# A change to a kernel

A Trainium2 kernel in raw Bass. Each change is traced through the code before it is run; then its result is given, and at the end why.

## The inputs

From the reference program:

~~~python
D_MODEL = 1024
BATCH = 1
SEQ = 256
DEPTH = 2
N_META = 16
EXPAND = 2
D_INNER = EXPAND * D_MODEL
BLOCK = 128
ROPE_THETA = 10000.0
EPS = 1e-6
NEG_INF = -1e30
MLA_HEADS = 8
MLA_Q_RANK = 384
MLA_KV_RANK = 256
MLA_NOPE = 128
MLA_ROPE = 64
MLA_QK = MLA_NOPE + MLA_ROPE
MLA_V = 128
MLA_WIDTH = MLA_HEADS * MLA_V
SWA_HEADS = 8
SWA_KV_HEADS = 2
SWA_REP = SWA_HEADS // SWA_KV_HEADS
SWA_HEAD_DIM = 128
SWA_WINDOW = 128
SWA_WIDTH = SWA_HEADS * SWA_HEAD_DIM
SWA_KV_WIDTH = SWA_KV_HEADS * SWA_HEAD_DIM
LRU_WIDTH = D_INNER
LRU_BLOCKS = 16
LRU_BLOCK_DIM = LRU_WIDTH // LRU_BLOCKS
LRU_C = 8.0
CONV_WIDTH = 4
CONV_PAD_LEFT = 2
CONV_PAD_RIGHT = 1
EVEN_SPLITS = (MLA_Q_RANK, MLA_KV_RANK, MLA_ROPE, SWA_WIDTH, SWA_KV_WIDTH, SWA_KV_WIDTH, D_INNER)
EVEN_IN = MLA_Q_RANK + MLA_KV_RANK + MLA_ROPE + SWA_WIDTH + 2 * SWA_KV_WIDTH + D_INNER
ODD_SPLITS = (LRU_WIDTH, D_INNER)
ODD_IN = LRU_WIDTH + D_INNER
N_EVEN = (DEPTH + 1) // 2
N_ODD = DEPTH // 2
CHUNK = 64
def setup_inputs(seed=0):
    out = dict(first_inputs(seed))
    for name, value in second_inputs(seed + 1).items():
        if name != "x":
            out[name + "_2"] = value
    return out
def setup_inputs(seed=0):
    import zlib
    import numpy as np
    out = dict(_drawn_inputs(seed))
    spreads = {}
    factors = {'norm_g': 7.154,
     'mla_g_q_lat': 8.0,
     'mla_g_kv_lat': 8.0,
     'mla_g_qn': 8.0,
     'mla_g_kn': 8.0,
     'swa_g_qn': 8.0,
     'swa_g_kn': 8.0,
     'swa_sink': 8.0,
     'lru_b_a': 64.0,
     'lru_b_x': 62.419,
     'lb_logits_2': 200.0,
     'hgrn_norm_2': 200.0,
     'lru_conv_b': 8.0,
     'ffn1_norm_2': 8.0,
     'ffn1_w_gate_2': 7.73,
     'ffn1_w_up_2': 7.203,
     'ffn1_w_down_2': 7.214,
     'mix_norm_2': 36.601,
     'pool_w_2': 5.001,
     'pool_scale_2': 51.553,
     'w_pool_proj_2': 4.983,
     'ffn2_norm_2': 8.0,
     'ffn2_w_gate_2': 7.696,
     'ffn2_w_up_2': 7.245,
     'ffn2_w_down_2': 7.247,
     'w_hgrn_proj_2': 3.05}
    for name, (base, spread) in spreads.items():
        noise = np.random.default_rng([zlib.crc32(name.encode()), seed]).standard_normal(out[name].shape)
        drawn = base * np.exp(spread * noise) if base else spread * noise
        out[name] = jnp.asarray(drawn.astype(out[name].dtype))
    for name, factor in factors.items():
        out[name] = (out[name] * factor).astype(out[name].dtype)
    return out
~~~

## The kernel

This version passes the check below. Parts that the changes do not touch are left out, as marked.

~~~python
from contextlib import ExitStack, contextmanager
import numpy as np
import concourse.bass as bass
from concourse import mybir
F32 = mybir.dt.float32
F32R = mybir.dt.float32r
U32 = mybir.dt.uint32
ALU = mybir.AluOpType
ACT = mybir.ActivationFunctionType
AX_X = mybir.AxisListType.X
P = 128
D = 1024
DC = D // P
# ... lines 14 to 16 left out
T2 = SEQ
EPS = 1e-6
LAYERS = 2
NEVER = -1e30
RING = 6
RAW = 3
LEAD = 4
# ... lines 24 to 26 left out
FFN_SLABS = 3 * FF
HEADS = 4
HD = HEADS * T2
LEVELS = (1, 2, 4, 8, 16, 32, 64, 128)
M_F, M_I, M_Q, M_U, M_OG, M_G, M_PW, M_MIX = 0, 4, 8, 12, 16, 20, 32, 37
MIX_SLABS = M_MIX + 2 * DC
LAYER_SLABS = 2 * FFN_SLABS + MIX_SLABS + 1
POOL_PAD = 16
MIX_TILES = 28
# ... lines 36 to 54 left out
C2 = 211
C_F1, C_MX, C_F2, C_PS, C_HN, C_LAYER = 0, 8, 16, 24, 28, 32
# ... lines 57 to 59 left out
    def at(self, k):
        return Slab(self.turn + (self.slot + k) // RING, (self.slot + k) % RING)
# ... lines 62 to 64 left out
class Count:
    def __init__(self, eng, sem):
        self.eng, self.sem, self.base, self.k = eng, sem, 0, 0
    def up(self, ins):
        ins.then_inc(self.sem, 1)
        self.k += 1
    def wait(self):
        self.eng.wait_ge(self.sem, self.base + self.k)
    def step(self, ins):
        self.up(ins)
        self.wait()
    @contextmanager
    def loop(self, i, trips, per):
        start = self.base + self.k
        self.base, self.k = start + i * per, 0
        yield
        assert self.k == per, f"{self.k} in a turn, not {per}"
        self.base, self.k = start + trips * per, 0
def f32(ap):
    return ap.bitcast(F32)
def program(nc, stream, x0, cols, rope, mats, band, levels, inv_count, out):
    slabs = stream.shape[0]
    ncols = cols.shape[1]
    with ExitStack() as ctx:
        def sb(name, shape, dt=F32):
            return ctx.enter_context(nc.sbuf_tensor(name, shape, dt))
        def sem(name):
            return ctx.enter_context(nc.semaphore(name))
        PS = ctx.enter_context(nc.psum_tensor("PS", [P, 8, 512], F32))
# ... lines 94 to 97 left out
        zf = sb("zf", [P, DC, T1])
        YH = sb("YH", [P, 16, T1], F32R)
        YL = sb("YL", [P, 16, T1], F32R)
# ... lines 101 to 107 left out
        C = sb("C", [P, ncols])
        ones = sb("ones", [P, P])
        warm = sb("warm", [P, 2])
        lb = sb("lb", [P, 12, LAYERS, HEADS])
        sp = sb("sp", [P, 4, 32])
# ... lines 113 to 120 stand in the diff
        taken = [0]
        def part(*dims):
            n = int(np.prod(dims))
            ap = work[:, taken[0]:taken[0] + n]
            taken[0] += n
            assert taken[0] <= work.shape[1], taken[0]
            if len(dims) == 2:
                return ap.rearrange("p (a b) -> p a b", a=dims[0])
            if len(dims) == 3:
                return ap.rearrange("p (a b c) -> p a b c", a=dims[0], b=dims[1])
            return ap
# ... lines 132 to 145 left out
        SB = [zflat[:, b * 3 * (T1 + 1):(b + 1) * 3 * (T1 + 1)].rearrange("p (a k) -> p a k", a=3) for b in range(2)]
# ... lines 147 to 150 left out
        XC = part(2, 4, T1)
        LA, LW, LI = part(2, 8, T1), part(2, 8, T1), part(2, 8, T1)
        GR, GS = part(2, 4, T2), part(4, T2)
        ptmp = part(T1)
        HS = zf[:, 0:2, :]
# ... lines 156 to 162 stand in the diff
        og = part(HD)
        gt = part(16, T2)
        u, wa, wb = (part(4, POOL_PAD + T2) for _ in range(3))
        rsb, rsc = part(T2), part(2)
        nH, nL = YH[:, DC:2 * DC, :], YL[:, DC:2 * DC, :]
        dH, dL = YH[:, 0:4, 0:T2], YL[:, 0:4, 0:T2]
        pH, pL = YH[:, 4:8, 0:T2], YL[:, 4:8, 0:T2]
        M = fz
        landed = [sem(f"landed{i}") for i in range(RAW)]
        hi_ready, lo_ready, w_used = sem("hi_ready"), sem("lo_ready"), sem("w_used")
        x_loaded, p_loaded, c_loaded, x_ready = sem("x_loaded"), sem("p_loaded"), sem("c_loaded"), sem("x_ready")
        consts, warm_ready = sem("consts"), sem("warm_ready")
# ... lines 175 to 179 left out
        dve_step, act_step, pool_step = sem("dve_step"), sem("act_step"), sem("pool_step")
        lb_d, lb_a = sem("lb_d"), sem("lb_a")
        tile_out, v_out = sem("tile_out"), sem("v_out")
# ... lines 183 to 191 left out
        sp_d, sp_a = sem("sp_d"), sem("sp_a")
        xcd_ready, xcp_ready, xhi_ready, xlo_ready, pre_done = sem("xcd_ready"), sem("xcp_ready"), sem("xhi_ready"), sem("xlo_ready"), sem("pre_done")
# ... lines 194 to 204 stand in the diff
        sums_ready = sem("sums_ready")
        xhi_done, xlo_done, xsq_ready, xss_ready = sem("xhi_done"), sem("xlo_done"), sem("xsq_ready"), sem("xss_ready")
# ... lines 207 to 214 left out
        def layer_slab(lay, k):
            return Slab(lay * LAYER_TURNS + TURN2, SLOT2).at(k)
        K_FFN = (0, FFN_SLABS + MIX_SLABS)
# ... lines 218 to 248 left out
        def _(sp):
            sp.dma_start(X[:], x0).then_inc(x_loaded, 16)
            sp.dma_start(ident[:], mats[:, 2, :]).then_inc(p_loaded, 16)
            sp.dma_start(C[:], cols).then_inc(p_loaded, 16)
# ... lines 253 to 261 left out
            for c in range(DC):
                sp.wait_ge(out_ready, c + 1)
                sp.dma_start(out[:, c, :], zf[:, c, 0:T2]).then_inc(stored, 16)
            sp.wait_ge(stored, 16 * DC)
        @block.gpsimd
        def _(pool):
            step = Count(pool, pool_step)
            pool.memset(ones[:], 1.0).then_inc(consts, 1)
            pool.memset(warm[:], 1.0).then_inc(warm_ready, 1)
# ... lines 271 to 278 stand in the diff
            step.step(pool.memset(U[:], 0.0))
# ... lines 280 to 296 left out
            def low_in(g, r):
                n, a = 4 * g + r, r % 2
                pool.wait_ge(xhi_ready, n + 1)
                pool.tensor_tensor(hL[:, a, :], XC[:, g % 2, r, :], f32(hH[:, a, :]), ALU.subtract).then_inc(xlo_ready, 1)
# ... lines 301 to 321 left out
            step.up(pool.memset(wa[:], 0.0))
            step.step(pool.memset(wb[:], 0.0))
            pool.memset(u[:], 0.0).then_inc(u2_clear, 1)
# ... lines 325 to 331 stand in the diff
                step.step(pool.tensor_tensor(wa[:, 2:4, B0:], wb[:, 2:4, B0:], wb[:, 2:4, B0 - 4:-4], ALU.add))
                step.step(pool.tensor_tensor(wb[:, 3, B0:], wa[:, 3, B0:], wa[:, 3, B0 - 8:-8], ALU.add))
                for g in range(4):
                    w = (wa, wb)[g % 2]
                    step.up(pool.tensor_tensor(w[:, g, B0:], w[:, g, B0:], inv[:, g, :], ALU.mult))
                step.wait()
                for g in range(4):
                    w = (wa, wb)[g % 2]
                    last = pool.tensor_tensor(wa[:, g, B0:], w[:, g, B0:], u[:, g, B0:], ALU.subtract)
                last.then_inc(d_ready, 1)
        def tree(buf, m):
            v = buf[:, :].rearrange("p (b two m) -> p b two m", two=2, m=m)
# ... lines 344 to 349 stand in the diff
            else:
                eng.wait_ge(xcp_ready, 2 * g + r - 1)
        @block.scalar
        def _(act):
            step = Count(act, act_step)
            def split(s):
                act.wait_ge(landed[s.slot % RAW], (s.turn * (RING // RAW) + s.slot // RAW + 1) * 16)
                if not (isinstance(s.turn, int) and s.turn == 0):
                    act.wait_ge(w_used, s.n - RING + 1)
                act.activation(w_hi[:, s.slot, :], raw[:, s.slot % RAW, :], ACT.Copy).then_inc(hi_ready, 1)
            def norm(v, xr, T, xo):
                for c in range(DC):
                    if xr is not None:
                        act.wait_ge(x_ready, xr + c // 2 + 1)
                    act.activation(zf[:, c, 0:T], X[:, c, xo:xo + T], ACT.Square).then_inc(sq_ready, 1)
# ... lines 365 to 371 left out
            def norm_hi(v, T):
                for c in range(DC):
                    act.wait_ge(zf_ready, v * DC + c + 1)
                    act.activation(zH[:, c, 0:T], zf[:, c, 0:T], ACT.Copy).then_inc(zhi_ready, 1)
            def enter(xr, col, last=False):
                def square(j):
                    act.wait_ge(x_ready, xr + j + 1)
                    act.activation(zf[:, 2 * j:2 * j + 2, 0:T2], X[:, 2 * j:2 * j + 2, XO:], ACT.Square).then_inc(xsq_ready, 1)
                def high(c):
                    act.wait_ge(x_ready, xr + c // 2 + 1)
                    act.activation(zH[:, c, 0:T2], X[:, c, XO:], ACT.Copy, scale=C[:, bass.ds(col + c, 1)]).then_inc(xhi_done, 1)
                for j in range(4):
                    if j == 3 or last:
                        square(j)
                    if not last:
                        high(2 * j)
                        high(2 * j + 1)
                    if j < 3 and not last:
                        square(j)
# ... lines 391 to 397 left out
            def ffn(base, f0, e):
                def turn(g, f, b, d):
# ... lines 400 to 404 left out
                    act.activation(sg[:, b, :], sg[:, b, :], ACT.Silu).then_inc(sg_ready, 1)
# ... lines 406 to 408 left out
                    act.activation(hH[:, b, 0:T2], hf[:, b, :], ACT.Copy).then_inc(hhi_ready, 1)
# ... lines 410 to 416 left out
            def mixer(lay, e):
                base = layer_slab(lay, K_MIX)
# ... lines 419 to 486 stand in the diff
                    for k in range(2):
                        later(M_OG + 2 * j + k)
                    if j == 5:
# ... lines 490 to 515 stand in the diff
                        split(base.at(mix_o(m - 1) + LEAD))
                    act.wait_ge(mf_ready, lay * DC + m + 1)
                    act.activation(hH[:, m % 2, 0:T2], hf[:, m % 2, :], ACT.Copy).then_inc(mhi_ready, 1)
                split(base.at(mix_o(DC - 1) + LEAD))
            def job(s, jobs, at=None):
                split(s.at(LEAD))
                act.wait_ge(w_used, s.n + 1)
                for j, dst, rows, width in jobs:
                    act.activation(dst, PS[0:rows, 4 + j % 4, 0:width], ACT.Copy).then_inc(job_out, 1)
# ... lines 525 to 549 left out
            def even_layer():
# ... lines 551 to 587 left out
                def exps(n):
                    b, kind = n % 2, n // NH
                    if kind == 0 and n >= 2:
                        act.wait_ge(t_done, n - 1)
                    for t, (_, m) in enumerate(ROWS):
                        act.wait_ge(nb_ready, 3 * n + t + 1)
                        src = PS[0:m, t, 0:T1] if kind == 0 else SB[b][0:m, t, :]
                        dst = SB[b][0:m, t, 0:T1] if kind == 0 else SB[b][0:m, t, :]
                        act.activation(dst, src, ACT.Exp, bias=stat[0:m, b, 1, t:t + 1], scale=qscale[0:m, n, t:t + 1] if kind == 0 else 1.0,
                                       accum_out=stat[0:m, b, 2, t:t + 1]).then_inc(e_done, 1)
# ... lines 598 to 625 left out
            def odd_layer():
# ... lines 627 to 637 left out
                def gates(g, r, s):
# ... lines 639 to 641 left out
                    for q in range(4):
# ... lines 643 to 648 left out
                        bias = (C_BX if q % 2 else C_BA) + 16 * d + n
                        dst = (LI if q % 2 else LW)[:, g % 2, 2 * r + d, :]
# ... lines 651 to 668 left out
                for g in range(GROUPS):
                    for p in range(2):
                        for a in range(2):
# ... lines 672 to 674 left out
                            act.wait_ge(w_used, s.n + 1)
                            if g:
                                act.wait_ge(gp_ready, 4 * (g - 1) + r + 1)
                            act.activation(GS[:, r, :], PS[:, 4 + j_gate(g, r) % 4, 0:T2], ACT.Sigmoid).then_inc(job_out, 1)
# ... lines 679 to 710 left out
            even_layer()
# ... lines 712 to 718 stand in the diff
                mixer(lay, lay * 3 + 1)
                enter(lay * 12 + XR2 + 4, lay * C_LAYER + C2 + C_F2)
                ffn(layer_slab(lay, K_FFN[1]), lay * 2 * FF + FF, lay * 3 + 2)
                split(layer_slab(lay, LAYER_SLABS - 1 + LEAD))
            enter(LAYERS * 12 + XR2 - 4, None, last=True)
            root(LAYERS * 3)
        @block.vector
        def _(dve):
            step = Count(dve, dve_step)
            def split(s):
                dve.wait_ge(hi_ready, highs(s))
                dve.tensor_tensor(w_lo[:, s.slot, :], raw[:, s.slot % RAW, :], f32(w_hi[:, s.slot, :]),
                                  ALU.subtract).then_inc(lo_ready, 1)
            def split_both(s):
                dve.wait_ge(landed[s.slot % RAW], (s.turn * (RING // RAW) + s.slot // RAW + 1) * 16)
                dve.wait_ge(w_used, s.n - RING + 1)
                step.step(dve.tensor_copy(w_hi[:, s.slot, :], raw[:, s.slot % RAW, :]))
                dve.tensor_tensor(w_lo[:, s.slot, :], raw[:, s.slot % RAW, :], f32(w_hi[:, s.slot, :]),
                                  ALU.subtract).then_inc(lo_ready, 1)
            def norm(v, xr, T, xo, col):
                dve.wait_ge(ssq_ready, v + 1)
                w, n = tiles(T)
                dve.tensor_scalar(rs[0:w, 0:n], PS[0:w, 6, 0:n], 1.0 / D, EPS, ALU.mult, ALU.add).then_inc(ms_ready, 1)
# ... lines 742 to 749 left out
                def low(c):
                    dve.wait_ge(zhi_ready, v * DC + c + 1)
                    dve.tensor_tensor(zL[:, c, 0:T], zf[:, c, 0:T], f32(zH[:, c, 0:T]), ALU.subtract).then_inc(zlo_ready, 1)
# ... lines 753 to 774 left out
            def enter(e, n, s, scale, col):
                def low(c):
                    dve.wait_ge(xhi_done, e * DC + c + 1)
                    dve.scalar_tensor_tensor(zL[:, c, 0:T2], X[:, c, XO:], C[:, bass.ds(col + c, 1)], f32(zH[:, c, 0:T2]),
                                             ALU.mult, ALU.subtract).then_inc(xlo_done, 1)
                residual(n, s, scale, 0)
                residual(n, s, scale, 1)
                low(0)
                low(1)
                residual(n, s, scale, 2)
                low(2)
                low(3)
                residual(n, s, scale, 3)
                low(4)
                low(5)
                fold(e)
                low(6)
                low(7)
# ... lines 793 to 798 left out
            def ffn(base, f0, e):
                def turn(g, f, b, d):
# ... lines 801 to 804 left out
                    dve.wait_ge(w_used, g.n + 1)
                    dve.tensor_tensor(sg[:, b, :], PS[:, 4 + b, 0:T2], rsb, ALU.mult).then_inc(ga_ready, 1)
                    dve.wait_ge(w_used, g.n + 2)
# ... lines 808 to 814 left out
                    dve.tensor_tensor(hL[:, b, 0:T2], hf[:, b, :], f32(hH[:, b, 0:T2]), ALU.subtract).then_inc(hlo_ready, 1)
                for f in range(2):
                    turn(base.at(ffn_g(f)), f0 + f, f, f > 0)
                with dve.Fori(0, FF // 2 - 1) as i:
                    for b in range(2):
# ... lines 820 to 827 stand in the diff
                    dve.scalar_tensor_tensor(zf[:, c, 0:T2], X[:, c, XO:], C[:, bass.ds(col + c, 1)], rsb,
                                             ALU.mult, ALU.mult).then_inc(zf_ready, 1)
                def low(c):
                    v = (lay + 2) * DC + c + 1
                    dve.wait_ge(zhi_ready, v)
                    dve.tensor_tensor(nL[:, c, 0:T2], zf[:, c, 0:T2], f32(nH[:, c, 0:T2]), ALU.subtract).then_inc(zlo_ready, 1)
# ... lines 834 to 836 left out
                for h in range(4):
                    dve.wait_ge(w_used, base.at(h).n + 1)
                    dve.tensor_tensor(heads(fz, h), PS[:, 4 + h, 0:T2], rsb, ALU.mult).then_inc(f_out, 1)
# ... lines 840 to 851 left out
                dve.wait_ge(fsig_ready, lay + 1)
                dve.scalar_tensor_tensor(Lg[:], fz[:], 0.0, Lg[:], ALU.min, ALU.subtract).then_inc(logsig_ready, 1)
                dve.wait_ge(logsig_ready, lay + 1)
                split(base.at(6 + LEAD))
                for h in range(4):
# ... lines 857 to 883 stand in the diff
                        factors(j, m)
# ... lines 885 to 893 left out
                    if j < 7:
                        dve.wait_ge(ps_ready, lay * 8 + j + 1)
                        sl, _ = tree(Sf, m)
# ... lines 897 to 899 left out
                        dve.tensor_tensor(pr, pr, pl[:, :, m - 1:m].to_broadcast([P, B, m]), ALU.add).then_inc(ps_ready, 1)
                    split(base.at(M_OG + 2 * j + 1 + LEAD))
                    if j == 6:
                        dve.wait_ge(dhi_ready, lay + 1)
                        dve.tensor_tensor(dL[:], wa[:, :, POOL_PAD:], f32(dH[:]), ALU.subtract).then_inc(dlo_ready, 1)
# ... lines 905 to 946 stand in the diff
                split(base.at(mix_o(DC - 1) + LEAD))
            lam = C[:, C_LAM:C_LAM + 32]
            def first_parts():
# ... lines 950 to 953 left out
                dve.tensor_tensor(lb[:, 0, 1], LB[:, 1], lb[:, 11, 0], ALU.subtract).then_inc(lb_d, 1)
            def middle_parts():
# ... lines 956 to 978 left out
                dve.tensor_scalar(lb[:, 6], lb[:, 9], 1e-18, None, ALU.max).then_inc(lb_d, 1)
# ... lines 980 to 986 left out
            def even_layer():
# ... lines 988 to 1029 left out
                def finish(i):
# ... lines 1031 to 1039 left out
                    else:
                        if kind not in KEYS:
                            step.wait()
# ... lines 1043 to 1048 left out
                            step.step(dve.tensor_tensor(ROT[:, b], ROT[:, b], XG[:, b], ALU.add))
                            last = dve.tensor_tensor(KS[:], ROT[:, b], UR, ALU.mult)
# ... lines 1051 to 1057 stand in the diff
                        unit(i)
                    if 0 < i <= len(UNITS):
# ... lines 1060 to 1062 left out
                dve.tensor_scalar(qscale[:, NH:], qscale[:, NH:], 1.0 / 128, EPS, ALU.mult, ALU.add).then_inc(qms_ready, 1)
# ... lines 1064 to 1204 left out
            for k in range(FIRST, LEAD):
                split(Slab(0, k))
# ... lines 1207 to 1218 stand in the diff
                residual(LAYERS * 3 + 1, layer_slab(LAYERS, -1), 0.5, j)
            fold(LAYERS * 3)
            root(LAYERS * 3)
# ... lines 1222 to 1226 left out
        def _(pe):
            def mm3(to, s, k, xh, xl, start, stop):
                wh, wl = w_hi[:, s.slot, k * P:(k + 1) * P], w_lo[:, s.slot, k * P:(k + 1) * P]
                pe.matmul(to, wh, xh, start=start, stop=False, skip_group_check=True)
                pe.matmul(to, wh, xl, start=False, stop=False, skip_group_check=True)
                return pe.matmul(to, wl, xh, start=False, stop=stop, skip_group_check=True)
# ... lines 1233 to 1247 left out
            def from_z(s, to, v=None, T=T2, xo=0):
# ... lines 1249 to 1253 left out
                last.then_inc(w_used, 1)
# ... lines 1255 to 1441 left out
            def enter(base, e, banks, columns=False):
                slabs = [base.at(i) for i in range(4)]
                def chunk(i, k):
                    return mm3(PS[:, banks[i], 0:T2], slabs[i], k, zH[:, k, 0:T2], zL[:, k, 0:T2], k == 0, k == DC - 1)
                pe.wait_ge(lo_ready, slabs[3].n + 1)
                for k in range(EARLY):
                    pe.wait_ge(xlo_done, e * DC + k + 1)
                    for i in range(4):
                        chunk(i, k)
                pe.wait_ge(xss_ready, e + 1)
                if columns:
                    for t in range(2):
                        pe.matmul(PS[:, 1, t:t + 1], zf[:, 0, t * P:(t + 1) * P], ones[:, 0:1], start=True, stop=True)
                pe.matmul(PS[:, 0, 0:T2], ones[:], zf[:, 0, 0:T2], start=True, stop=True).then_inc(xss_done, 1)
                for i in range(4):
                    for k in range(EARLY, DC):
                        if i == 0:
                            pe.wait_ge(xlo_done, e * DC + k + 1)
                        last = chunk(i, k)
                    last.then_inc(w_used, 1)
# ... lines 1462 to 1479 left out
            def mixer(lay, e):
# ... lines 1481 to 1495 stand in the diff
                    s = base.at(M_I + q)
# ... lines 1497 to 1505 left out
                    last.then_inc(w_used, 1)
                def pairs(a, b):
                    for h in range(HEADS):
                        for t in range(2):
                            n = h * T2 + t * P
                            last = pe.matmul(PS[:, h // 2, (h % 2) * T2 + t * P:(h % 2) * T2 + (t + 1) * P],
                                             a[:, n:n + P], b[:, n:n + P], start=True, stop=True, skip_group_check=True)
# ... lines 1513 to 1519 stand in the diff
                        n = M_OG + 2 * j + k
                        project(n, n - M_Q)
# ... lines 1522 to 1528 stand in the diff
                            last = pe.matmul(PS[:, 2, h * P:(h + 1) * P], M[:, n:n + P], M[:, n + P:n + 2 * P],
                                             start=True, stop=True, skip_group_check=True)
                        last.then_inc(lv_done, 1)
# ... lines 1532 to 1538 stand in the diff
                project(M_G + 12, M_G + 12 - M_Q)
                pe.wait_ge(a_ready, lay * 9 + 9)
                pe.wait_ge(v_out, lay + 1)
# ... lines 1542 to 1547 left out
                last.then_inc(o_done, 1)
                project(M_G + 13, M_G + 13 - M_Q)
                pe.wait_ge(osq_ready, lay + 1)
                for n in range(8):
                    last = pe.matmul(PS[:, 0, n:n + 1], Lg[:, n * P:(n + 1) * P], ones[:, 0:1], start=True, stop=True)
                last.then_inc(oss_done, 1)
# ... lines 1554 to 1559 left out
                pe.wait_ge(plo_ready, lay + 1)
                for m in range(DC + 1):
                    b = m % 2
                    if m < DC:
                        s = base.at(mix_p(m))
                        pe.wait_ge(lo_ready, s.n + 1)
                        if m == 0:
                            pe.wait_ge(tile_out, lay * MIX_TILES + MIX_TILES)
                        if m >= 2:
                            pe.wait_ge(mf_ready, lay * DC + m - 1)
                        for k in range(DC):
                            if m == 0 and k == 4:
                                pe.wait_ge(glo_ready, lay + 1)
                            xh, xl = (pH, pL) if k < 4 else (dH, dL)
                            last = mm3(PS[:, 4 + b, (k // 4) * T2:(k // 4 + 1) * T2], s, k, xh[:, k % 4, :], xl[:, k % 4, :],
                                       k % 4 == 0, k % 4 == 3)
                        last.then_inc(w_used, 1)
# ... lines 1577 to 1589 stand in the diff
                s = layer_slab(lay, LAYER_SLABS - 1)
                pe.wait_ge(lo_ready, s.n + 1)
                pe.matmul(PS[:, 7, 0:P], ones[:], ones[:], start=True, stop=True).then_inc(w_used, 1)
            pe.wait_ge(xss_ready, LAYERS * 3 + 1)
            pe.matmul(PS[:, 0, 0:T2], ones[:], zf[:, 0, 0:T2], start=True, stop=True).then_inc(xss_done, 1)
# ... lines 1595 to 1674 left out
def _constants():
# ... lines 1676 to 1690 left out
    bias = np.where(seen, 0.0, NEVER).astype(np.float32)
# ... lines 1692 to 1723 left out
~~~

## The check

Each version is built for the chip and then run in the instruction-level simulator with its race detector on. The run must end, and the outputs must be finite and agree with the reference within bounds. A version can fail by a data race, a semaphore race, a deadlock, NaN or inf, wrong values, a read of memory that it has not written, or a refusal by the build. The simulator fills memory that was never written with NaN and refuses most reads of bytes that still belong to an earlier tile.

## Change 1, to the kernel above

~~~diff
--- before.py
+++ after.py
@@ -113,8 +113,8 @@
         rms = sb("rms", [P, 8])
         qscale = sb("qscale", [P, 2 * NH, 3])
         gain = sb("gain", [P, 1])
-        fixed = sb("fixed", [P, 3])
-        eps_col, step_cols = fixed[:, 0:1], fixed[:, 1:3]
+        fixed = sb("fixed", [P, 1])
+        eps_col = fixed[:, 0:1]
         stat = sb("stat", [P, 2, 3, 3])
         sg, hf = zf[:, 0:2, 0:T2], zf[:, 2:4, 0:T2]
         work = sb("work", [P, 22464])
@@ -156,7 +156,7 @@
         taken[0] = 0
         lv = part(8, P)
         inv = part(4, T2)
-        fz, qz, Ee, Lg, Mx, Kt, Qt, Pf, Sf = (part(HD) for _ in range(9))
+        fz, Ee, Lg, Mx, Kt, Qt, Pf, Sf = (part(HD) for _ in range(8))
         Aa = part(2 * HEADS, P)
         Ab = Sf[:, 0:HEADS * P].rearrange("p (h s) -> p h s", s=P)
         V = Mx[:, :].rearrange("p (t n) -> p t n", t=2)
@@ -194,11 +194,10 @@
         tau_ready, la_ready, sw_ready, li_ready, gp_ready = sem("tau_ready"), sem("la_ready"), sem("sw_ready"), sem("li_ready"), sem("gp_ready")
         lws_ready, ls_ready, oylo_ready = sem("lws_ready"), sem("ls_ready"), sem("oylo_ready")
         fsig_ready, logsig_ready, mixf_ready = sem("fsig_ready"), sem("logsig_ready"), sem("mixf_ready")
-        kq_ready, ksig_ready, qsig_ready, ps_ready, ex_ready = sem("kq_ready"), sem("ksig_ready"), sem("qsig_ready"), sem("ps_ready"), sem("ex_ready")
+        ksig_ready, ps_ready, ex_ready = sem("ksig_ready"), sem("ps_ready"), sem("ex_ready")
         m_ready, lv_done, a_ready = sem("m_ready"), sem("lv_done"), sem("a_ready")
         d_ready, dhi_ready, dlo_ready = sem("d_ready"), sem("dhi_ready"), sem("dlo_ready")
-        pf_ready, phi_ready, plo_ready = sem("pf_ready"), sem("phi_ready"), sem("plo_ready")
-        gsig_ready, ogsig_ready = sem("gsig_ready"), sem("ogsig_ready")
+        phi_ready, plo_ready = sem("phi_ready"), sem("plo_ready")
         o_done, osq_ready, oss_done, odiag_ready, ospread_done, oms_ready, oroot_ready = sem("o_done"), sem("osq_ready"), sem("oss_done"), sem("odiag_ready"), sem("ospread_done"), sem("oms_ready"), sem("oroot_ready")
         hg_ready, ghi_ready, glo_ready = sem("hg_ready"), sem("ghi_ready"), sem("glo_ready")
         mf_ready, mhi_ready, mlo_ready = sem("mf_ready"), sem("mhi_ready"), sem("mlo_ready")
@@ -271,8 +270,6 @@
             pool.memset(stat[:], 0.0).then_inc(consts, 1)
             pool.memset(qscale[:], 1.0).then_inc(consts, 1)
             pool.memset(fixed[:, 0:1], EPS).then_inc(consts, 1)
-            pool.memset(fixed[:, 1:2], 1.0).then_inc(consts, 1)
-            pool.memset(fixed[:, 2:3], 0.5).then_inc(consts, 1)
             pool.wait_ge(uout_ready, len(UNITS))
             pool.dma_start(MASK, band).then_inc(m_loaded, 16)
             pool.wait_ge(x_ready, 4)
@@ -325,7 +322,7 @@
             pool.wait_ge(u2_clear, 1)
             pool.wait_ge(c2_loaded, 32)
             B0 = POOL_PAD
-            with pool.Fori(0, LAYERS) as lay, step.loop(lay, LAYERS, 8):
+            for lay in range(LAYERS):
                 pool.wait_ge(tile_out, lay * MIX_TILES + 8)
                 step.step(pool.tensor_tensor(wa[:, :, B0:], u[:, :, B0:], u[:, :, B0 - 1:-1], ALU.add))
                 step.step(pool.tensor_tensor(wb[:, 1:4, B0:], wa[:, 1:4, B0:], wa[:, 1:4, B0 - 2:-2], ALU.add))
@@ -344,6 +341,10 @@
             return v[:, :, 0, :], v[:, :, 1, :]
         def tiles(T):
             return (96, 3) if T == T1 else (P, T // P)
+        def heads(buf, h):
+            return buf[:, h * T2:(h + 1) * T2]
+        def mix_bank(j):
+            return 4 + (j % 4 if j < 24 else j % 2)
         def conv_done(eng, g, r):
             if r < 2:
                 eng.wait_ge(xcd_ready, 2 * g + r + 1)
@@ -419,68 +420,69 @@
                 def normed(c):
                     act.wait_ge(zf_ready, (lay + 2) * DC + c + 1)
                     act.activation(nH[:, c, 0:T2], zf[:, c, 0:T2], ACT.Copy).then_inc(zhi_ready, 1)
-                def take(k, j, dst):
+                def tile(k):
                     k += k >= M_PW
                     split(base.at(k + LEAD))
                     act.wait_ge(w_used, base.at(k).n + 1)
-                    act.activation(dst, PS[:, 4 + j % 2, 0:T2], ACT.Copy).then_inc(tile_out, 1)
+                def later(k):
+                    j = k - M_Q
+                    tile(k)
+                    at = PS[:, mix_bank(j), 0:T2]
+                    if k < M_U:
+                        last = act.activation(heads(Qt, k - M_Q), at, ACT.Silu)
+                    elif k < M_OG:
+                        last = act.activation(u[:, k - M_U, POOL_PAD:], at, ACT.Copy)
+                    elif k < M_G:
+                        h = k - M_OG
+                        hn = lay * C_LAYER + C2 + C_HN + h
+                        act.activation(heads(og, h), at, ACT.Copy, scale=C[:, hn:hn + 1])
+                        last = act.activation(heads(Ee, h), at, ACT.Tanh, scale=0.5)
+                    else:
+                        last = act.activation(gt[:, k - M_G, :], at, ACT.Tanh, scale=0.5)
+                    last.then_inc(tile_out, 1)
                 split(base.at(LEAD))
                 root(e, True)
+                act.preload_act_table_set("natural_log_exp_and_others")
                 for k in range(1, 4):
                     split(base.at(k + LEAD))
                 act.wait_ge(f_out, lay * 4 + 4)
                 step.step(act.activation(Ee[:], fz[:], ACT.Abs))
                 split(base.at(M_I + LEAD))
                 step.step(act.activation(Ee[:], Ee[:], ACT.Exp, scale=-1.0))
+                act.activation(Lg[:], Ee[:], ACT.Ln, bias=1.0).then_inc(fsig_ready, 1)
                 for c in range(4):
                     normed(c)
-                for c in range(4, 6):
-                    normed(c)
                 split(base.at(M_I + 1 + LEAD))
-                act.activation(Lg[:], Ee[:], ACT.Ln, bias=1.0).then_inc(fsig_ready, 1)
-                for c in range(6, DC):
+                for c in range(4, DC):
                     normed(c)
                 split(base.at(M_I + 2 + LEAD))
                 act.wait_ge(logsig_ready, lay + 1)
                 for h in range(4):
-                    sl = slice(h * T2, (h + 1) * T2)
-                    step.up(act.activation(Pf[:, sl], Lg[:, sl], ACT.Abs, bias=lb[:, 10, lay, h:h + 1]))
+                    step.up(act.activation(heads(Pf, h), heads(Lg, h), ACT.Abs, bias=lb[:, 10, lay, h:h + 1]))
                 step.wait()
                 step.step(act.activation(Pf[:], Pf[:], ACT.Exp, scale=-1.0))
                 split(base.at(M_I + 3 + LEAD))
                 act.activation(Pf[:], Pf[:], ACT.Ln, bias=1.0).then_inc(mixf_ready, 1)
-                for h in range(4):
-                    take(M_Q + h, h, qz[:, h * T2:(h + 1) * T2])
-                act.activation(Kt[:], fz[:], ACT.Sigmoid, scale=-1.0).then_inc(ksig_ready, 1)
-                act.wait_ge(tile_out, lay * MIX_TILES + 4)
-                act.activation(og[:], qz[:], ACT.Sigmoid).then_inc(qsig_ready, 1)
-                def later(k):
-                    if k < M_OG:
-                        take(k, k - M_Q, u[:, k - M_U, POOL_PAD:])
-                    elif k < M_G:
-                        act.wait_ge(kq_ready, lay + 1)
-                        take(k, k - M_Q, og[:, (k - M_OG) * T2:(k - M_OG + 1) * T2])
-                    else:
-                        take(k, k - M_Q, gt[:, k - M_G, :])
+                for k in range(M_Q, M_U):
+                    later(k)
                 def exps(j, m):
                     act.wait_ge(ps_ready, lay * 8 + j + 1)
+                    ml, mr = tree(M, m)
                     if j:
                         act.wait_ge(lv_done, lay * 9 + j + 1)
-                    ml, mr = tree(M, m)
-                    act.activation(ml, tree(Sf, m)[0], ACT.Exp).then_inc(ex_ready, 1)
+                        act.activation(ml, tree(Sf, m)[0], ACT.Exp).then_inc(ex_ready, 1)
                     act.activation(mr, tree(Pf, m)[1], ACT.Exp).then_inc(ex_ready, 1)
                 act.wait_ge(u2_clear, 1)
                 later(M_U)
                 act.wait_ge(ps_ready, lay * 8 + 1)
+                act.activation(Kt[:], Sf[:], ACT.Exp).then_inc(ksig_ready, 1)
+                exps(0, 1)
+                for k in range(M_U + 1, M_OG):
+                    later(k)
                 act.wait_ge(w_used, base.at(M_I + 3).n + 1)
                 for t in range(2):
                     last = act.activation(V[:, t, :], PS[:, 2 + t, :], ACT.Copy, scale=rsc[:, t:t + 1])
                 last.then_inc(v_out, 1)
-                later(M_U + 1)
-                act.wait_ge(ksig_ready, lay + 1)
-                exps(0, 1)
-                for k in range(M_U + 2, M_OG):
-                    later(k)
                 for j, m in enumerate(LEVELS):
                     if j:
                         exps(j, m)
@@ -490,26 +492,23 @@
                         act.wait_ge(d_ready, lay + 1)
                         act.activation(dH[:], wa[:, :, POOL_PAD:], ACT.Copy).then_inc(dhi_ready, 1)
                 split(base.at(M_PW + LEAD))
+                act.wait_ge(w_used, base.at(M_PW).n + 1)
+                for g in range(4):
+                    ps = lay * C_LAYER + C2 + C_PS + g
+                    last = act.activation(pH[:, g, :], PS[:, 6 + g // 2, (g % 2) * T2:(g % 2 + 1) * T2], ACT.Copy,
+                                          scale=C[:, ps:ps + 1])
+                last.then_inc(phi_ready, 1)
                 later(M_G + 12)
-                act.wait_ge(pf_ready, lay * 4 + 4)
-                act.activation(pH, zf[:, 0:4, 0:T2], ACT.Copy).then_inc(phi_ready, 1)
                 act.wait_ge(o_done, lay + 1)
                 act.activation(Lg[:], PS[:, 2:4, :], ACT.Square).then_inc(osq_ready, 1)
                 later(M_G + 13)
                 act.activation(warm[:, 1:2], warm[:, 0:1], ACT.Sqrt)
                 act.wait_ge(oms_ready, lay + 1)
                 act.activation(rms[:], rms[:], ACT.Sqrt).then_inc(oroot_ready, 1)
-                act.wait_ge(tile_out, lay * MIX_TILES + 24)
-                act.activation(Ee[:], og[:], ACT.Sigmoid).then_inc(ogsig_ready, 1)
                 later(M_G + 14)
-                for c in (0, 2):
-                    act.activation(gt[:, 4 * c:4 * c + 4, :], gt[:, 4 * c:4 * c + 4, :], ACT.Sigmoid).then_inc(gsig_ready, 1)
                 later(M_G + 15)
-                act.wait_ge(hg_ready, lay * 4 + 4)
+                act.wait_ge(hg_ready, lay + 1)
                 act.activation(dH, zf[:, 4:8, 0:T2], ACT.Copy).then_inc(ghi_ready, 1)
-                act.wait_ge(tile_out, lay * MIX_TILES + MIX_TILES)
-                for c in (1, 3):
-                    act.activation(gt[:, 4 * c:4 * c + 4, :], gt[:, 4 * c:4 * c + 4, :], ACT.Sigmoid).then_inc(gsig_ready, 1)
                 for m in range(DC):
                     split(base.at(mix_p(m) + LEAD))
                     if m:
@@ -712,7 +711,7 @@
             norm(1, 0, T1, 0)
             norm_hi(1, T1)
             odd_layer()
-            with act.Fori(0, LAYERS) as lay, step.loop(lay, LAYERS, 7):
+            for lay in range(LAYERS):
                 enter(lay * 12 + XR2 - 4, lay * C_LAYER + C2 + C_F1)
                 ffn(layer_slab(lay, K_FFN[0]), lay * 2 * FF, lay * 3)
                 enter(lay * 12 + XR2, lay * C_LAYER + C2 + C_MX)
@@ -820,8 +819,6 @@
                         g = base.at(ffn_g(2 + b))
                         turn(Slab(g.turn + i, g.slot), f0 + i * 2 + 2 + b, b, True)
                 split(base.at(FFN_SLABS - 1 + LEAD))
-            def heads(buf, h):
-                return buf[:, h * T2:(h + 1) * T2]
             def mixer(lay, e, col):
                 base = layer_slab(lay, K_MIX)
                 def normed(c):
@@ -857,27 +854,23 @@
                     step.up(dve.tensor_scalar(heads(Mx, h), heads(Lg, h), lb[:, 8, lay, h:h + 1], lb[:, 7, lay, h:h + 1],
                                               ALU.add, ALU.max))
                 split(base.at(7 + LEAD))
-                step.up(dve.memset(Sf[:], 0.0))
+                for h in range(4):
+                    step.up(dve.scalar_tensor_tensor(heads(Sf, h), heads(Lg, h), lb[:, 8, lay, h:h + 1], heads(fz, h),
+                                                     ALU.add, ALU.subtract))
                 step.wait()
                 dve.wait_ge(mixf_ready, lay + 1)
                 dve.tensor_tensor(Pf[:], Pf[:], Mx[:], ALU.add).then_inc(ps_ready, 1)
                 for k in range(8, 12):
                     split(base.at(k + LEAD))
-                dve.wait_ge(ksig_ready, lay + 1)
-                for h in range(4):
-                    step.up(dve.tensor_scalar(heads(Kt, h), heads(Kt, h), lb[:, 9, lay, h:h + 1], None, ALU.mult))
-                step.wait()
-                dve.wait_ge(qsig_ready, lay + 1)
-                dve.tensor_tensor(Qt[:], qz[:], og[:], ALU.mult).then_inc(kq_ready, 1)
-                dve.wait_ge(kq_ready, lay + 1)
                 psA = PS[:, 0:2, :].rearrange("p b (c s) -> p (b c) s", s=P)
                 def factors(j, m):
-                    dve.wait_ge(ex_ready, lay * 16 + 2 * j + 2)
-                    ml, mr = tree(M, m)
-                    step.up(dve.tensor_tensor(ml, ml, tree(Kt, m)[0], ALU.mult))
+                    dve.wait_ge(ex_ready, lay * 15 + 2 * j + 1)
+                    mr = tree(M, m)[1]
                     dve.tensor_tensor(mr, mr, tree(Qt, m)[1], ALU.mult).then_inc(m_ready, 1)
+                split(base.at(M_U + LEAD))
+                dve.wait_ge(tile_out, lay * MIX_TILES + 4)
                 factors(0, 1)
-                for k in range(M_U, M_OG):
+                for k in range(M_U + 1, M_OG):
                     split(base.at(k + LEAD))
                 for j, m in enumerate(LEVELS):
                     if j:
@@ -905,42 +898,42 @@
                 dve.wait_ge(lv_done, lay * 9 + 9)
                 dve.tensor_copy(Ab[:], PS[:, 2, :].rearrange("p (h s) -> p h s", s=P)).then_inc(a_ready, 1)
                 split(base.at(M_PW + LEAD))
+                dve.wait_ge(tile_out, lay * MIX_TILES + 12)
+                step.up(dve.scalar_tensor_tensor(og[:], Ee[:], 1.0, og[:], ALU.add, ALU.mult))
                 split(base.at(M_PW + 1 + LEAD))
-                dve.wait_ge(w_used, base.at(M_PW).n + 1)
+                dve.wait_ge(phi_ready, lay + 1)
                 for g in range(4):
-                    dve.tensor_scalar(zf[:, g, 0:T2], PS[:, 6 + g // 2, (g % 2) * T2:(g % 2 + 1) * T2],
-                                      C[:, bass.ds(lay * C_LAYER + C2 + C_PS + g, 1)], None, ALU.mult).then_inc(pf_ready, 1)
-                dve.wait_ge(phi_ready, lay + 1)
-                dve.tensor_tensor(pL, zf[:, 0:4, 0:T2], f32(pH), ALU.subtract).then_inc(plo_ready, 1)
+                    ps = lay * C_LAYER + C2 + C_PS + g
+                    last = dve.scalar_tensor_tensor(pL[:, g, :], PS[:, 6 + g // 2, (g % 2) * T2:(g % 2 + 1) * T2], C[:, ps:ps + 1],
+                                                    f32(pH[:, g, :]), ALU.mult, ALU.subtract)
+                last.then_inc(plo_ready, 1)
+                step.wait()
+                dve.wait_ge(osq_ready, lay + 1)
+                step.up(dve.tensor_tensor(og[:], og[:], PS[:, 2:4, :].rearrange("p b t -> p (b t)"), ALU.mult))
+                dve.wait_ge(oss_done, lay + 1)
+                dve.tensor_scalar(rms[:], PS[:, 0, 0:8], 4.0 / P, 4.0 * EPS, ALU.mult, ALU.add).then_inc(oms_ready, 1)
                 split(base.at(M_PW + 2 + LEAD))
-                dve.wait_ge(oss_done, lay + 1)
-                dve.tensor_scalar(rms[:], PS[:, 0, 0:8], 1.0 / P, EPS, ALU.mult, ALU.add).then_inc(oms_ready, 1)
                 dve.wait_ge(oroot_ready, lay + 1)
                 step.step(dve.reciprocal(rms[:], rms[:]))
                 dve.tensor_tensor(Lg[:, :].rearrange("p (n t) -> p n t", t=P), ident[:, None, :].to_broadcast([P, 8, P]),
                                   rms[:, :, None].to_broadcast([P, 8, P]), ALU.mult).then_inc(odiag_ready, 1)
-                step.step(dve.tensor_copy(Mx[:], PS[:, 2:4, :].rearrange("p b t -> p (b t)")))
-                dve.wait_ge(ogsig_ready, lay + 1)
-                step.up(dve.tensor_tensor(og[:], og[:], Ee[:], ALU.mult))
                 split(base.at(M_PW + 3 + LEAD))
                 dve.wait_ge(ospread_done, lay + 1)
-                step.step(dve.tensor_tensor(Mx[:], Mx[:], PS[:, 0:2, :].rearrange("p b t -> p (b t)"), ALU.mult))
-                for h in range(4):
-                    dve.scalar_tensor_tensor(zf[:, 4 + h, 0:T2], heads(Mx, h), C[:, bass.ds(lay * C_LAYER + C2 + C_HN + h, 1)],
-                                             heads(og, h), ALU.mult, ALU.mult).then_inc(hg_ready, 1)
+                dve.tensor_tensor(zf[:, 4:8, 0:T2], og[:, :].rearrange("p (h t) -> p h t", h=4),
+                                  PS[:, 0:2, :].rearrange("p b (h t) -> p (b h) t", h=2), ALU.mult).then_inc(hg_ready, 1)
                 dve.wait_ge(ghi_ready, lay + 1)
                 dve.tensor_tensor(dL, zf[:, 4:8, 0:T2], f32(dH), ALU.subtract).then_inc(glo_ready, 1)
                 split(base.at(M_PW + 4 + LEAD))
                 for m in range(DC):
                     b = m % 2
-                    if m % 4 == 0:
-                        dve.wait_ge(gsig_ready, lay * 4 + m // 2 + 2)
+                    if m == 0:
+                        dve.wait_ge(tile_out, lay * MIX_TILES + MIX_TILES)
                     split(base.at(mix_p(m) + LEAD))
                     if m:
                         split(base.at(mix_o(m - 1) + LEAD))
                     dve.wait_ge(w_used, base.at(mix_p(m)).n + 1)
-                    step.step(dve.tensor_tensor(gt[:, m::DC, :], PS[:, 4 + b, :].rearrange("p (c t) -> p c t", c=2),
-                                                gt[:, m::DC, :], ALU.mult))
+                    step.step(dve.scalar_tensor_tensor(gt[:, m::DC, :], gt[:, m::DC, :], 1.0,
+                                                       PS[:, 4 + b, :].rearrange("p (c t) -> p c t", c=2), ALU.add, ALU.mult))
                     dve.tensor_tensor(hf[:, b, :], gt[:, m, :], gt[:, DC + m, :], ALU.add).then_inc(mf_ready, 1)
                     dve.wait_ge(mhi_ready, lay * DC + m + 1)
                     dve.tensor_tensor(hL[:, b, 0:T2], hf[:, b, :], f32(hH[:, b, 0:T2]), ALU.subtract).then_inc(mlo_ready, 1)
@@ -1051,7 +1044,7 @@
                     last.then_inc(uout_ready, 1)
                 step.up(dve.tensor_tensor(gain[:], C[:, C_QN:C_QN + 1], C[:, C_KN:C_KN + 1], ALU.mult))
                 dve.wait_ge(c_loaded, 16 * 3)
-                dve.wait_ge(consts, 6)
+                dve.wait_ge(consts, 4)
                 for i in range(16):
                     split(even(E_G + i + LEAD))
                     if i < len(UNITS):
@@ -1207,12 +1200,12 @@
             even_layer()
             norm(1, 0, T1, 0, C_N1)
             odd_layer()
-            with dve.Fori(0, LAYERS) as lay, step.loop(lay, LAYERS, 45):
-                enter(lay * 3, lay * 3 + 1, layer_slab(lay, -1), step_cols[:, bass.ds(lay, 1)], lay * C_LAYER + C2 + C_F1)
+            for lay in range(LAYERS):
+                enter(lay * 3, lay * 3 + 1, layer_slab(lay, -1), 0.5 if lay else 1.0, lay * C_LAYER + C2 + C_F1)
                 ffn(layer_slab(lay, K_FFN[0]), lay * 2 * FF, lay * 3)
                 enter(lay * 3 + 1, lay * 3 + 2, layer_slab(lay, FFN_SLABS - 1), 0.5, lay * C_LAYER + C2 + C_MX)
                 mixer(lay, lay * 3 + 1, lay * C_LAYER + C2 + C_MX)
-                enter(lay * 3 + 2, lay * 3 + 3, layer_slab(lay, K_FFN[1] - 1), 1.0, lay * C_LAYER + C2 + C_F2)
+                enter(lay * 3 + 2, lay * 3 + 3, layer_slab(lay, K_FFN[1] - 1), 0.5, lay * C_LAYER + C2 + C_F2)
                 ffn(layer_slab(lay, K_FFN[1]), lay * 2 * FF + FF, lay * 3 + 2)
                 split(layer_slab(lay, LAYER_SLABS - 1 + LEAD))
             for j in range(4):
@@ -1481,15 +1474,17 @@
                 base = layer_slab(lay, K_MIX)
                 def project(k, j, first=False):
                     s = base.at(k + (k >= M_PW))
-                    if j >= 2:
+                    if j >= 24:
                         pe.wait_ge(tile_out, lay * MIX_TILES + j - 1)
+                    elif j >= 4:
+                        pe.wait_ge(tile_out, lay * MIX_TILES + j - 3)
                     else:
                         pe.wait_ge(f_out, lay * 4 + j + 1)
                     pe.wait_ge(lo_ready, s.n + 1)
                     for c in range(DC):
                         if first:
                             pe.wait_ge(zlo_ready, (lay + 2) * DC + c + 1)
-                        last = mm3(PS[:, 4 + j % 2, 0:T2], s, c, nH[:, c, 0:T2], nL[:, c, 0:T2], c == 0, c == DC - 1)
+                        last = mm3(PS[:, mix_bank(j), 0:T2], s, c, nH[:, c, 0:T2], nL[:, c, 0:T2], c == 0, c == DC - 1)
                     last.then_inc(w_used, 1)
                 enter(base, e, (4, 5, 6, 7), True)
                 for q in range(4):
@@ -1513,7 +1508,8 @@
                     last.then_inc(lv_done, 1)
                 for k in range(M_Q, M_OG):
                     project(k, k - M_Q, k == M_Q)
-                pe.wait_ge(kq_ready, lay + 1)
+                pe.wait_ge(ksig_ready, lay + 1)
+                pe.wait_ge(tile_out, lay * MIX_TILES + 4)
                 pairs(Kt, Qt)
                 for j, m in enumerate(LEVELS):
                     for k in range(2):
@@ -1522,7 +1518,7 @@
                     pe.wait_ge(m_ready, lay * 8 + j + 1)
                     pe.wait_ge(a_ready, lay * 9 + j + 1)
                     if m < P:
-                        pairs(M, M)
+                        pairs(M if j else Kt, M)
                     else:
                         for h in range(HEADS):
                             n = h * T2
@@ -1532,7 +1528,7 @@
                 s = base.at(M_PW)
                 pe.wait_ge(lo_ready, s.n + 1)
                 pe.wait_ge(dlo_ready, lay + 1)
-                pe.wait_ge(v_out, lay + 1)
+                pe.wait_ge(tile_out, lay * MIX_TILES + 24)
                 for g in range(4):
                     last = mm3(PS[:, 6 + g // 2, (g % 2) * T2:(g % 2 + 1) * T2], s, g, dH[:, g, :], dL[:, g, :], True, True)
                 last.then_inc(w_used, 1)
@@ -1577,13 +1573,13 @@
                     if m:
                         pe.wait_ge(mlo_ready, lay * DC + m)
                         down(base.at(mix_o(m - 1)), *half(1 - b), m == 1, m == DC)
-            pe.wait_ge(consts, 6)
+            pe.wait_ge(consts, 4)
             norm(0, T1)
             even_layer()
             pe.wait_ge(x_ready, 4)
             norm(1, T1)
             odd_layer()
-            with pe.Fori(0, LAYERS) as lay:
+            for lay in range(LAYERS):
                 ffn(layer_slab(lay, K_FFN[0]), lay * 2 * FF, lay * 3)
                 mixer(lay, lay * 3 + 1)
                 ffn(layer_slab(lay, K_FFN[1]), lay * 2 * FF + FF, lay * 3 + 2)
~~~

### Trace

Step 1. Hunks in order.
- `fixed` shrinks to one column and `step_cols` goes.
- `qz` goes, so every later part of `work` moves down by HD = 1024 columns.
- Semaphores kq, qsig, pf, gsig and ogsig go.
- Two pool memsets go; `consts` waits drop from 6 to 4.
- The layer loops of pool, act, dve and pe become Python loops.
- `heads` and `mix_bank` move to or appear in program scope.
- ACT mixer: tiles are evacuated with Silu, Copy or Tanh. Kt = Exp(Sf), the level-0 left write is gone, and pH comes from PSUM.
- DVE mixer: Sf starts at log k, `factors` multiplies only the right half, and og, rms and gt are rearranged.
- The third `enter` scale goes 1.0 to 0.5.
- PE: four projection banks, `pairs(Kt, M)` at level 0, new tile_out waits.

Step 2. `consts`. Before: ones, stat, qscale and three on fixed made 6. Now there is one on fixed, total 4, matching both changed waits. Other waiters on `consts`, if any, are left out. `step_cols` held 1.0 and 0.5; `0.5 if lay else 1.0` gives the same values.

Step 3. Unrolled loops. `Count.base` stays put and `k` grows, so waits stay exact, and the per-turn assertions vanish with `step.loop`. `layer_slab(lay, -1)` with lay 0 uses Python floor division and is valid. Slices such as `C[:, hn:hn + 1]` need an integer lay, which now exists.

Step 4. Banks. `mix_bank`: j = 0..23 uses 4 + j % 4; j = 24..27 uses banks 4, 5, 4, 5.
- j = 2 writes bank 6 after `f_out` 3, the DVE read of PS[4+2].
- j = 4 (bank 4) waits tile_out 1, so tile 0 is out. j = 23 waits 20, so tile 19, its bank's last user, is out.
- j = 24 (bank 4, last user 20) waits 23. j = 25 (bank 5, last 21) waits 24. j = 26 waits 25, so tile 24 is out. j = 27 waits 26.

M_PW writes banks 6 and 7 and waits tile_out 24, so tiles 22 and 23 are out. No bank is overwritten early.

Step 5. Readers of banks 6 and 7. ACT waits `w_used` for M_PW, writes pH, and `phi_ready` follows the last of four. DVE waits `phi_ready`, reads the same banks for pL, then increments `plo_ready`. PE waits `plo_ready` before the final loop. ACT and DVE never meet on a bank. pL takes one PSUM input and one SBUF input, which the Trainium skill's PSUM page allows.

Step 6. ex_ready. Level 0 gives one increment, levels 1..7 two each: 15 a layer. `lay * 15 + 2 * j + 1` asks 1, 3, ..., 15. Exact in both layers.

Step 7. Does DVE overwrite Sf while ACT still reads it for Kt? DVE's level-0 update follows `factors(0, 1)`, which waits ex_ready 1, incremented by an Exp queued after the Kt Exp. The Trainium skill's tensor engine page calls ACT strict FIFO, and the kernel's own `last.then_inc(v_out, 1)` covers two writes the same way. Issue order alone would be weak, but the increment fires on completion of the later ACT instruction. No race shows.

Step 8. Level 0: `pairs(M if j else Kt, M)`. Are M's left halves unwritten? `M = fz`, and DVE wrote all of fz at `f_out`. They hold finite gate logits. The mr write to fz comes after ps_ready, and DVE's read of fz into Sf is closed by `step.wait()` before ps_ready. The wanted pairs are left column s of Kt with right column t of M. Others must be masked; that line is left out, but unwanted pairs were produced before too. `exps(1)` waits lv_done 2, after PE's level-0 read.

Step 9. Meaning of Sf. Mx = max(Lg + lb8, lb7) makes lb8 the log of (1 - bound), and Lg is log sigmoid(fz). Lg - fz = log sigmoid(-fz), so Sf = log k, replacing `Kt * lb9`. The tree adds decay totals, so exp(Sf left) already holds k. If the 1e-18 floor on lb6 alone feeds lb8, k is about 1e-18 instead of zero, far below EPS once squared. Rounding at magnitudes near 40 is a few 1e-6. All exponents are at or below zero, so no overflow.

Step 10. Factors of two. sigmoid = (1 + tanh(x/2))/2. og = (Ee + 1)·og is twice the gate product; rms uses 4/P and 4·EPS, giving half the reciprocal root. These cancel. The mixer gates are doubled by (gt + 1), and the 0.5 in the third `enter` repairs that. The pool branch has no gate of its own before this one.

Step 11. DVE order around og. The first op waits tile_out 12, which is j = 11, the last og tile; Ee was written just before og's increment. `step.wait()` precedes the PSUM multiply; that waits osq_ready, so ACT's read of banks 2 and 3 is over. `step.step(reciprocal)` waits for it before `hg_ready`'s read. PE rewrites bank 0 only after odiag_ready, behind the rms read. hg shapes are [P, 4, 256] on each side, and (b h) merges at stride 256.

Step 12. Deadlock. ACT waits `w_used` M_PW before splitting M_PW + 1 + LEAD. PE's M_PW needs only its slab's low, dlo and tile_out 24, all earlier on ACT and DVE. DVE then waits for phi after that split, whose high comes in ACT's `later(M_G + 12)`, after phi. No cycle. Early: DVE's split(M_U + LEAD) needs the high from `later(M_U)`, whose project j = 4 needs slab 12's low, done at k = 8. At m = 0 DVE waits tile_out 28; slab 36's low is long done and splits reach M_PW + 8. ACT's last tile precedes its wait on hg. It runs.

Step 13. Moved parts. New u, wa and wb span 16384 to 19648, cleared by the pool after waits at lines 301 to 321, left out. Old ones spanned 17408 to 20672. The odd layer's parts lie there too; their start and those waits are unseen, so the printed lines show no fault. rsb moves likewise, but ACT and DVE write it after the odd layer. lv and inv do not move.

Step 14. WAR over layers. u in layer 1 is written after ACT waited d_ready; pool's wa in layer 1 waits tile_out 36, behind the DVE read through f_out. Qt and Kt of layer 1 follow PE's old reads through f_out.

Step 15. `act.preload_act_table_set("natural_log_exp_and_others")` names a set that the Trainium skill's ScalarE page lists with exp and ln. The call itself is not otherwise printed; nothing shows it refused.

Step 16. Weighing. No certain fault is found. The remaining risks are the early clear of shifted u and wb, and the preload call. The riskiest new access is PE's read of M's unwritten-this-level left half at level 0, closed by `dve.tensor_tensor(heads(fz, h), PS[:, 4 + h, 0:T2], rsb, ALU.mult)`. The forecast is that the version passes.

Verdict before the run: it passes the check (chance of passing: 80 in 100).

### Result

The version passed the check. It also gave the right result on a Trainium2 chip.

## Why change 1 passed

A near version failed with a data race:

~~~text
PsumBankConflict: PSUM bank conflict (core 0): Activation READ(PS) and the earlier DVE READ(PS) both use PSUM bank 2, partitions 0-31, and nothing orders them: the earlier instruction is DVE instruction #1007 and engine Activation is only synchronized with DVE instructions through #999.
Prior Instruction I-4444 : DVE TensorTensor wait:S[o_done]>=1 out=[dt.float32@work_set+11264:[[22464, 128], [1, 1024]]] in=[dt.float32@work_set+11264:[[22464, 128], [1, 1024]], dt.float32@PS_set+1024:[[4096, 128], [1, 1024]]] op=AluOpType.mult  update:S[dve_step]++1
[cut]
~~~

From that version to this one:

~~~diff
--- before.py
+++ after.py
@@ -909,5 +909,5 @@
                 last.then_inc(plo_ready, 1)
                 step.wait()
-                dve.wait_ge(o_done, lay + 1)
+                dve.wait_ge(osq_ready, lay + 1)
                 step.up(dve.tensor_tensor(og[:], og[:], PS[:, 2:4, :].rearrange("p b t -> p (b t)"), ALU.mult))
                 dve.wait_ge(oss_done, lay + 1)
~~~

The easiest place to break is the new early read of banks 2 and 3. The old kernel copied `PS[:, 2:4, :]` only after `oroot_ready`, behind ACT's own sequence. The change multiplies `og` by these banks much earlier, close to ACT's `act.activation(Lg[:], PS[:, 2:4, :], ACT.Square).then_inc(osq_ready, 1)`.

The line that keeps it right is `dve.wait_ge(osq_ready, lay + 1)`. It fires on completion of the Square, so the DVE read starts after ACT's read, and since ACT waits `o_done`, after PE's writes too.

The near version waited `o_done` instead. ACT's Square waits the same semaphore, so both reads were released together. Its message names exactly this: a DVE TensorTensor with `wait:S[o_done]>=1`, reading PS at `+1024` (bank 2) into work at `+11264` (`og`), against an Activation READ of bank 2, "nothing orders them".

The rule is in the message and in the Trainium skill's PSUM page: two engines on one bank and quadrant at once collide, reads against reads included. Two reads would be harmless in SBUF; here they are not.

The trace in hindsight. The forecast was right. Step 11 decided it: "that waits osq_ready, so ACT's read of banks 2 and 3 is over" is the line that the near version lacks. Step 16 ranked the level-0 read of M as riskiest instead; that read is sound.

Recounted: 4 `consts`; 15 `ex_ready` a layer; `og` at 11264, as the message prints; `u` to `wb` from 16384 to 19648.

Step 8 (masking), step 11 (the bank 0 rewrite after `odiag_ready`) and step 13 (the clears' waits) rested on left-out lines, and step 15 on a call not otherwise printed. The pass settles these doubts for the simulator, and the correct chip result shows the preload call was accepted.

To carry over. When a DVE read of a PSUM bank is moved earlier, check that it and any ACT read of that bank are ordered, one behind the other's completion, not merely both behind the PE writes that release both readers.
